# A change to a kernel

A Trainium2 kernel in Tile. Each change is traced through the code before it is run; then its result is given, and at the end why.

## The inputs

From the reference program:

~~~python
D_MODEL = 2048
BATCH = 1
SEQ = 512
DEPTH = 1
HEAD_DIM = 128
CHUNK = 128
A_GROUPS = D_MODEL // 256
D_A = A_GROUPS * HEAD_DIM
ATTN_PATTERNS = ((128, 1), (512, 4), (2048, 16))
HEADS_PER_GROUP = D_MODEL // 512
B_HEADS = HEADS_PER_GROUP * len(ATTN_PATTERNS)
D_B = B_HEADS * HEAD_DIM
D_B_OUT = HEADS_PER_GROUP * HEAD_DIM
D_FF = 4 * D_MODEL
Q_BLOCK = 128
ALIBI_MAX_EXP = 8.0
EPS = 1e-6
SPLITS = (D_A, 2 * D_A, 2 * D_A + D_B, 2 * D_A + 2 * D_B, 2 * D_A + 3 * D_B,
          2 * D_A + 3 * D_B + D_MODEL)
IN_COLS = 2 * D_A + 3 * D_B + 2 * D_MODEL
kernel_name = 'hybrid_gmlp_dilated_attn_gated_block'
_first_inputs = setup_inputs
_narrow_inputs = setup_inputs
~~~

The reference program's inputs, by name, type and shape:

~~~text
x: float32 [1, 512, 2048]
c: float32 [1, 2048]
w_ada: float32 [1, 2048, 12288]
b_ada: float32 [1, 12288]
g_mix: float32 [1, 2048]
w_in: float32 [1, 2048, 10752]
b_in: float32 [1, 10752]
g_v: float32 [1, 1024]
b_v: float32 [1, 1024]
w_s: float32 [1, 8, 128, 128]
b_s: float32 [1, 8, 128]
w_oa: float32 [1, 1024, 2048]
w_ob: float32 [1, 512, 2048]
w_out: float32 [1, 2048, 2048]
g_mlp: float32 [1, 2048]
w1: float32 [1, 2048, 8192]
b1: float32 [1, 8192]
w2: float32 [1, 8192, 2048]
b2: float32 [1, 2048]
g_final: float32 [2048]
~~~

## The kernel

This version passes the check below. Parts that the changes do not touch are left out, as marked.

~~~python
import math
import numpy as np
import concourse.bacc as _bacc
import concourse.bass as bass
import concourse.tile as _tile
from concourse import mybir
from concourse.bass_utils import run_bass_kernel_spmd as _run
from concourse.masks import make_identity
F32 = mybir.dt.float32
F32R = mybir.dt.float32r
AF = mybir.ActivationFunctionType
ALU = mybir.AluOpType
AX = mybir.AxisListType
T = 512
D = 2048
KT = 16
# ... lines 17 to 24 left out
NP = 28
NW = 7
MASKED = 2e38
def _distances():
    i = np.arange(128)
    d = np.full((128, 512), MASKED, np.float64)
    e = i[:, None] + 128 - np.arange(256)[None, :]
    d[:, 0:256] = np.where((e >= 0) & (e <= 128), e, MASKED)
    e = 4 * (i[:, None] - i[None, :])
    d[:, 256:384] = np.where(e >= 0, e * 2.0 ** (-8.0 / 3), MASKED)
    d[:, 384:512] = np.where((e >= 0) & (e % 16 == 0), e * 2.0 ** (-16.0 / 3), MASKED)
    return d.astype(np.float32)
def _body(tc, x, c, w_ada, b_ada, g_mix, w_in, b_in, g_v, b_v, w_s, b_s, w_oa, w_ob, w_out,
          g_mlp, w1, b1, w2, b2, g_final, dist, out):
    nc = tc.nc
    x, c = x[0], c
    w_ada, w_in, w_oa, w_ob, w_out, w1, w2 = (a[0] for a in (w_ada, w_in, w_oa, w_ob, w_out, w1, w2))
    w_s, b_s, out = w_s[0], b_s[0], out[0]
    pe, act, dve, pool = nc.tensor, nc.scalar, nc.vector, nc.gpsimd
    with tc.tile_pool(name="const", bufs=1) as cp, \
            tc.tile_pool(name="pw", bufs=1) as pw, \
            tc.tile_pool(name="ps", bufs=1, space=bass.MemoryType.PSUM) as pp, \
            tc.tile_pool(name="dram", bufs=1, space=bass.MemoryType.DRAM) as dp:
        cnt = [0]
        def nm(s):
            cnt[0] += 1
            return f"{s}_{cnt[0]}"
        pools = {}
        def open_pool(key, side):
            ctx = tc.tile_pool(name=nm(key), bufs=1, side=side, reuse_waits="tile")
            pools[key] = ctx, ctx.__enter__()
# ... lines 56 to 64 stand in the diff
            return pw.tile(shape, F32, name=nm(s), tag="wr", bufs=DEPTH)
        def k4r(s):
            return k4([128, 2, T], s, F32R)
        def f2(s):
            return pools["f2"][1].tile([128, T], F32, name=nm(s), tag="f2", bufs=16)
        def bank(s):
            return pp.tile([128, T], F32, name=nm(s), tag="mm", bufs=6)
        def misc(s):
            return pp.tile([128, T], F32, name=nm(s), tag="ms", bufs=2)
        def small(shape, s, bufs=2):
            return pw.tile(shape, F32, name=nm(s), tag=f"sm{shape[1]}", bufs=bufs)
        raw = {}
# ... lines 77 to 82 stand in the diff
                state["issued"] += 1
                ld = steps[n].get("load")
                if ld is None:
                    continue
                src, shape = ld
                t = k4(shape, "ld") if steps[n].get("own") else wr(shape, "wr")
                if isinstance(src, list):
                    for z, part_src in enumerate(src):
                        nc.sync.dma_start(out=t[:, :, z, :], in_=part_src)
                else:
                    nc.sync.dma_start(out=t, in_=src)
# ... lines 94 to 100 stand in the diff
                    else:
# ... lines 102 to 110 stand in the diff
        def front(n):
            st = steps[n]
            issue_ahead(n)
            if "front" in st:
                st["front"](raw.pop(n, None))
            elif st.get("load") is not None:
                st["hl"] = wsplit(raw.pop(n), st["load"][1])
        def run(look=2):
            n, f, ahead = len(steps), 0, 0
            for j in range(n):
                while f < n:
                    wb = steps[f].get("wb", 0)
                    if f > j and (steps[f].get("seq") or (wb and ahead >= look)):
                        break
                    ahead += wb
                    front(f)
                    f += 1
                if "region" in steps[j]:
                    steps[j]["region"]()
                if "back" in steps[j]:
                    steps[j]["back"](*steps[j].get("hl", ()))
                ahead -= steps[j].get("wb", 0)
            steps.clear()
            raw.clear()
            state["issued"] = 0
        def mm3(ps, wh, wl, a, start, stop):
            pe.matmul(ps, lhsT=wh, rhs=a[:, 0, :], start=start, stop=False)
            pe.matmul(ps, lhsT=wh, rhs=a[:, 1, :], start=False, stop=False)
            pe.matmul(ps, lhsT=wl, rhs=a[:, 0, :], start=False, stop=stop)
        def split(src, dst):
            act.activation(dst[:, 0, :], src, AF.Copy)
            dve.tensor_tensor(dst[:, 1, :], src, dst[:, 0, :].bitcast(F32), op=ALU.subtract)
# ... lines 143 to 155 left out
        gb2 = cp.tile([128, KT], F32, name="gb2")
# ... lines 157 to 159 left out
        region = tc.manual_schedule(engines={mybir.EngineType.Activation, mybir.EngineType.SP})
        region.__enter__()
        rows = lambda ap: ap.rearrange("(k p) -> k p", p=128)
        sa = k4([128, 128], "sa")
# ... lines 164 to 166 left out
        sbt = k4([128, 128], "sbt")
# ... lines 168 to 170 left out
        sct = k4([128, 128], "sct")
# ... lines 172 to 180 left out
        act.activation(warm, cact[:, 0:1], AF.Sqrt, bias=epsc, scale=0.0)
        vec_cols(sbt, vb, 128, 0)
        vec_cols(sct, vc, 80, 0)
        dve.tensor_scalar(b_ada1[:, 0:16], bada_col[:, 16:32], 1.0, None, op0=ALU.add)
        dve.tensor_scalar(b_ada1[:, 16:32], bada_col[:, 64:80], 1.0, None, op0=ALU.add)
        dve.tensor_scalar(qbias, bin_col[:, 16:28], 128.0 ** -0.5, None, op0=ALU.mult)
        def mod_cols(p, sec, j0, n):
            o = mods[:, sec * 16 + j0:sec * 16 + j0 + n]
            if sec in (1, 4):
                g, b = (gmix_col, b_ada1[:, 0:16]) if sec == 1 else (gmlp_col, b_ada1[:, 16:32])
                dve.tensor_tensor(o, p, b[:, j0:j0 + n], op=ALU.add)
                dve.tensor_tensor(o, o, g[:, j0:j0 + n], op=ALU.mult)
            else:
                b = bada_col[:, sec * 16:sec * 16 + 16]
                dve.tensor_tensor(o, p, b[:, j0:j0 + n], op=ALU.add)
            if sec == 5:
                dve.tensor_tensor(gb2[:, j0:j0 + n], o, b2_col[:, j0:j0 + n], op=ALU.mult)
        mod = lambda sec, k: mods[:, sec * 16 + k:sec * 16 + k + 1]
        wav = w_ada.rearrange("(k p) c -> p k c", p=128)
        def col_sums(acc, n):
            o = small([128, 8], "cs", 2)
            for j in range(0, n, 4):
# ... lines 203 to 206 left out
                dve.tensor_reduce(o[:, j:j + m], p[:, :m * 128].rearrange("p (j c) -> p j c", j=m), axis=AX.X, op=ALU.add)
            return o[:, :n]
        def ada_steps(sec, j0, n, own=False):
# ... lines 210 to 213 left out
            for kb in range(0, KT, per):
                per_b = min(per, KT - kb)
                def fr(w, kb=kb, per_b=per_b):
                    for q in range(per_b):
                        kt = kb + q
                        s = cact[:, kt:kt + 1]
                        if kt < 2:
                            box[kt] = k4([128, cols], "acc")
                            dve.tensor_scalar(box[kt], w[:, q, :], s, None, op0=ALU.mult)
                        else:
                            a = box[kt % 2]
                            dve.scalar_tensor_tensor(a, w[:, q, :], s, a, op0=ALU.mult, op1=ALU.add)
                st = dict(load=(wav[:, kb:kb + per_b, sec * D + j0 * 128:sec * D + (j0 + n) * 128],
                                [128, per_b, cols]), own=own, front=fr)
                if kb + per_b == KT:
                    def bk():
                        dve.tensor_tensor(box[0], box[0], box[1], op=ALU.add)
                        mod_cols(col_sums(box[0], n), sec, j0, n)
                    st["back"] = bk
                res.append(st)
# ... lines 234 to 236 left out
        def ada_dual(j0, n):
# ... lines 238 to 240 left out
            for kb in range(0, KT, per):
                def fr(w, kb=kb):
                    for q in range(per):
                        kt = kb + q
                        s = cact[:, kt:kt + 1]
                        if kt < 2:
                            box[kt] = k4([128, 2, n * 128], "acc")
                            dve.tensor_scalar(box[kt], w[:, q], s, None, op0=ALU.mult)
                        else:
                            a = box[kt % 2]
                            dve.scalar_tensor_tensor(a, w[:, q], s, a, op0=ALU.mult, op1=ALU.add)
                st = dict(load=(dual_src(kb, per, j0, n), [128, per, 2, n * 128]), own=True, seq=True, front=fr)
                if kb + per == KT:
                    def bk():
                        a = box[0].rearrange("p z c -> p (z c)")
                        dve.tensor_tensor(a, a, box[1].rearrange("p z c -> p (z c)"), op=ALU.add)
# ... lines 257 to 259 left out
                    st["back"] = bk
                res.append(st)
# ... lines 262 to 270 left out
        xt_d = dp.tile([KT, 128, T], F32, name="xt_d")
        def x_step(r, hf):
            def fr(t):
                xs[r, hf] = t
                if "sq" not in rb:
                    rb["sq"] = k4([128, 1024], "sq")
                act.activation(rb["sq"], t, AF.Square, accum_out=ss[:, r * 2 + hf:r * 2 + hf + 1])
            return dict(load=(xr[r][:, hf * 1024:(hf + 1) * 1024], [128, 1024]), own=True, seq=True, front=fr)
# ... lines 279 to 291 left out
        def x_norm(k):
            if k % 2 == 0:
                xn["t"] = k4([128, 2, T], "xn")
            xn[k] = xn["t"][:, k % 2, :]
            if k < 2:
                dve.tensor_tensor(xn[k], xt[k], rb["ps"], op=ALU.mult)
            else:
                pool.tensor_tensor(xn[k], xt[k], rb["bc"], op=ALU.mult)
            if k == 1:
                rb["bc"] = k4([128, T], "rbc")
                dve.tensor_copy(rb["bc"], rb["ps"])
        def x_stats():
            ssv = ss.rearrange("p (r h) -> p h r", h=2)
            dve.tensor_tensor(rstd, ssv[:, 0], ssv[:, 1], op=ALU.add)
            act.activation(rstd, rstd, AF.Sqrt, bias=epsc, scale=1.0 / D)
            dve.reciprocal(rstd, rstd)
            diag = k4([128, NR, 128], "diag")
            dve.tensor_tensor(diag, ident[:, None, :].to_broadcast([128, NR, 128]),
                              rstd[:, :, None].to_broadcast([128, NR, 128]), op=ALU.mult)
# ... lines 311 to 318 left out
        def make_h(k):
            t = xn[k]
            act.activation(t, t, AF.Identity, bias=mod(0, k), scale=mod(1, k))
# ... lines 322 to 327 left out
        part = {}
        qk = {}
        def qk_evict(h, j, p):
# ... lines 331 to 335 left out
            if j < 3:
                act.activation(o, p, AF.Identity, bias=qbias[:, ct - 16:ct - 15], scale=128.0 ** -0.5)
            else:
                act.activation(o, p, AF.Identity, bias=bin_col[:, ct:ct + 1])
            qk[h, j] = t
        CUTS = (0, 2, 6, 12, 16)
# ... lines 342 to 346 left out
        def start_step(h, k):
            def bk(wh, wl):
                first, last = k in CUTS, k + 1 in CUTS
                for j in range(6):
                    if first:
                        psq[j] = bank("q")
                    mm3(psq[j], wh[:, j, :], wl[:, j, :], hT[k], first, last)
# ... lines 354 to 357 left out
                    if k + 1 == CUTS[1]:
                        qk[h, j] = f2("qk")
                        bias = qbias[:, ct:ct + 1] if j < 3 else bin_col[:, 16 + ct:17 + ct]
# ... lines 361 to 363 left out
                    if k + 1 == CUTS[1]:
                        act.activation(o, p, AF.Identity, bias=bias, scale=sc)
                    else:
                        dve.scalar_tensor_tensor(o, p, sc, o, op0=ALU.mult, op1=ALU.add)
            box = {}
            def fr(r):
                box["hl"] = wsplit(r, [128, 6, 128], pool if h == 0 and k < 12 else dve)
            return (dict(load=(qk_w[k][:, :, h, :], [128, 6, 128]), front=fr, seq=True),
                    dict(back=lambda: bk(*box["hl"]), seq=True))
        vt = {}
        vbox = {}
        def start_v(g, k):
            def bk(wh, wl):
                if k == 0:
                    for q in range(2):
                        vt[g, q] = k4([128, 2, T], "v")
                for r in range(NR):
                    if k in CUTS:
                        vbox[r] = bank("v")
                    for q in range(2):
                        cs = slice(r * 128, (r + 1) * 128) if g == 0 else slice(r, T, NR)
                        ah, al = (hT[k + q][:, z, cs] for z in range(2))
                        first, last = k + q in CUTS, k + q + 1 in CUTS
                        pe.matmul(vbox[r], lhsT=ah, rhs=wh[:, q, :], start=first, stop=False)
                        pe.matmul(vbox[r], lhsT=ah, rhs=wl[:, q, :], start=False, stop=False)
                        pe.matmul(vbox[r], lhsT=al, rhs=wh[:, q, :], start=False, stop=last)
                    if last:
# ... lines 391 to 393 left out
                        else:
                            dve.tensor_tensor(o, vbox[r], o, op=ALU.add)
                        if k + 2 == KT:
                            pool.tensor_tensor(o, o, vbox["b", g], op=ALU.add)
            box = {}
            c0 = C_VV + g * 512
            def fr(t):
                if k + 2 == KT:
                    vbox["b", g] = f2("vbias")
                    nc.sync.dma_start(out=vbox["b", g], in_=b_in[0:1, c0:c0 + 512].to_broadcast([128, T]))
                box["hl"] = wsplit(t, [128, 2, 512])
            return (dict(load=(win_p[:, k:k + 2, c0:c0 + 512], [128, 2, 512]), front=fr, seq=True),
                    dict(back=lambda: bk(*box["hl"]), seq=True))
        def do(f, *a):
            steps.append(dict(back=lambda: f(*a), seq=True))
# ... lines 409 to 413 left out
        steps.extend(ada_dual(0, 1))
        for r in range(NR):
            steps.append(x_step(r, 0))
        do(x_trans, 0)
        do(x_trans, 1)
        for r in range(NR):
            steps.append(x_step(r, 1))
            do(x_trans, 2 + r)
        do(x_stats)
        steps.append(items[0][0])
# ... lines 424 to 431 left out
        def push_block():
            j0, st = blocks.pop(0)
            steps.append(st)
# ... lines 435 to 441 left out
        for i, (h, k) in enumerate(ws):
            while h == 0 and blocks and blocks[0][0] <= k:
# ... lines 444 to 446 left out
            if i + 1 < len(items):
                steps.append(items[i + 1][0])
            steps.append(items[i][1])
            for z in range(10):
                if late:
                    do(*late.pop(0))
            while blocks and tot - len(blocks) < OFF + RATE * (i + 1):
# ... lines 454 to 457 left out
        steps.append(dict(region=lambda: region.__exit__(None, None, None)))
        bg = []
        for sec in (2, 4, 3, 5):
            for j0 in (0, 8):
                bg.extend(ada_steps(sec, j0, 8))
        tick = [0]
        def add(st):
            steps.append(st)
            tick[0] += 0.66
            if bg and tick[0] >= 1:
                tick[0] -= 1
                steps.append(bg.pop(0))
        def ws_tile(col, n_k, wv, acts, epi, kpb=8):
            box = {}
            for kb in range(0, n_k, kpb):
# ... lines 473 to 479 left out
                add(dict(load=(wv[:, kb:kb + kpb, col:col + 128], [128, kpb, 128]), back=bk, wb=1))
# ... lines 481 to 494 left out
        def stat(s):
            return pw.tile([128, 2, 4], F32, name=nm(s), tag="stat", bufs=8)
        def attention(h):
            slope = 2.0 ** (-8.0 * (h + 1) / 12)
            box = {}
            hs = slice(h * 128, (h + 1) * 128)
# ... lines 501 to 564 left out
            def turn(z):
                def bk():
                    s = box["s", z]
                    t = k4([128, 8, 128], "pt")
                    for half in range(2):
# ... lines 570 to 579 left out
                        elif half == 0:
# ... lines 581 to 585 left out
            def values():
# ... lines 587 to 589 left out
                for n in range(NR):
                    for c, kb in enumerate((n - 1, n) if n else (0,)):
                        todo.append((y[:, blk(n)], 0, kb, box["t", 0][:, n * 2 + c]))
                for r in range(NR):
                    for g in (1, 2):
                        todo.append((yr[:, r], g, r, box["t", 1][:, r * 2 + g - 1]))
                for m, (o, g, b, t) in enumerate(todo):
                    pe.matmul(o, lhsT=vt[g, b // 2][:, b % 2, hs], rhs=t, start=m == 0, stop=m == len(todo) - 1,
                              skip_group_check=True)
                yb[h] = k4r("yb")
                split(y, yb[h])
            return [dict(back=f) for f in (local_scores, strided_scores, merge, turn(0), turn(1), values)]
        inter = []
        def spread(sts):
            inter.extend(sts)
        plain_add = add
        def add(st):
            plain_add(st)
            if inter:
                steps.append(inter.pop(0))
        heads = [attention(h) for h in range(HEADS)]
        weave = lambda a, b: [a[0], a[1], b[0], a[2], b[1], a[3], b[2], a[4], a[5], b[3], b[4], b[5]]
        slots = weave(heads[0], heads[1])
        for h in range(2, HEADS):
            for j in range(6):
                ws_tile(C_Q + j * 512 + h * 128, KT, win_p, lambda k: hT[k], lambda p, h=h, j=j: qk_evict(h, j, p))
                steps.append(slots.pop(0))
        slots = weave(heads[2], heads[3])
        vA = {}
        def va_steps(hf):
            box = {}
            for kb in range(8):
                def bk(h, l, kb=kb):
                    if kb == 0:
                        bt = f2("vab")
                        nc.sync.dma_start(out=bt, in_=b_in[0:1, C_V + hf * 512:C_V + (hf + 1) * 512].to_broadcast([128, T]))
# ... lines 626 to 628 left out
                    for n in range(NR):
                        for q in range(2):
                            a = hT[kb * 2 + q]
                            av = [a[:, z, n * 128:(n + 1) * 128] for z in range(2)]
                            first, last = kb == 0 and q == 0, kb == 7 and q == 1
                            pe.matmul(box[n], lhsT=av[0], rhs=h[:, q, :], start=first, stop=False)
                            pe.matmul(box[n], lhsT=av[0], rhs=l[:, q, :], start=False, stop=False)
                            pe.matmul(box[n], lhsT=av[1], rhs=h[:, q, :], start=False, stop=last)
                        if kb == 7:
                            t = f2("va")
                            dve.tensor_tensor(t, box[n], box["b"], op=ALU.add)
                            act.activation(t, t, AF.Gelu_apprx_tanh)
                            vA[n, hf] = t
                add(dict(load=(win_p[:, kb * 2:kb * 2 + 2, C_V + hf * 512:C_V + (hf + 1) * 512], [128, 2, 512]), back=bk, wb=1))
        gm = {}
        def gm_loads():
            w = k4([128, 8, 128], "w_s")
# ... lines 646 to 649 left out
            for nme, src in (("g", g_v), ("b", b_v)):
                t = k4([128, DA], "lnr")
                nc.sync.dma_start(out=t, in_=src[0:1].to_broadcast([128, DA]))
                gm[nme] = t
            bt = k4([128, 8, 128], "bsb")
            nc.sync.dma_start(out=bt, in_=b_s[None].to_broadcast([128, 8, 128]))
            gm["bs"] = bt
        def ws_prep():
            w = gm["w"]
            wt = k4([128, 8, 128], "w_st")
# ... lines 660 to 666 left out
        def ln_stats():
# ... lines 668 to 674 left out
            act.activation(rs, mv.rearrange("p (n t) -> p t n", t=2)[:, 1], AF.Sqrt, bias=epsc)
            dve.reciprocal(rs, rs)
            gm["mv"], gm["rs"] = mv, rs
        def ln_apply(n, hf):
            def bk():
                t, mv, rs = vA[n, hf], gm["mv"], gm["rs"]
                hs = slice(hf * 512, (hf + 1) * 512)
                dve.tensor_scalar(t, t, mv[:, n * 2:n * 2 + 1], rs[:, n:n + 1], op0=ALU.subtract, op1=ALU.mult)
                dve.tensor_tensor(t, t, gm["g"][:, hs], op=ALU.mult)
                dve.tensor_tensor(t, t, gm["b"][:, hs], op=ALU.add)
            return dict(back=bk)
        at = len(steps)
# ... lines 687 to 690 left out
        for st in tail:
            steps.append(st)
            n_w += st.get("wb", 0)
            if st.get("wb") and n_w > 2 and slots:
                steps.append(slots.pop(0))
                if not slots:
                    steps.append(dict(back=gm_loads))
        assert not slots
        steps.append(dict(back=ws_prep))
        steps.append(dict(back=ln_stats))
# ... lines 701 to 703 left out
        def u_epi(g, p):
            us[g] = f2("u")
            act.activation(us[g], p, AF.Gelu_apprx_tanh, bias=bin_col[:, g:g + 1])
        def fv_step(g):
            def bk():
# ... lines 709 to 713 left out
                dve.tensor_tensor(pv, pv, gm["bs"][:, g:g + 1, :].to_broadcast([128, NR, 128]), op=ALU.add)
                dve.tensor_tensor(us[g], p, us[g], op=ALU.mult)
                yA[g] = k4r("ya")
                split(us[g], yA[g])
            return dict(back=bk)
        for pr in range(4):
            ws_pair(C_U + pr * 256, list(range(KT)), win_p, lambda k: hT[k], lambda j, p, pr=pr: u_epi(pr * 2 + j, p))
            spread([fv_step(pr * 2), fv_step(pr * 2 + 1)])
# ... lines 722 to 724 left out
        def gate_tile(d):
            box = {}
            def ga(p):
                box["s"] = k4([128, 2, T], "sg")
                act.activation(box["s"][:, 0], p, AF.Sigmoid, bias=bin_col[:, 52 + d:53 + d])
            def gb(p):
                act.activation(box["s"][:, 1], p, AF.Sigmoid, bias=bin_col[:, 68 + d:69 + d])
            def oa(p):
                mg[d] = f2("mg")
                dve.tensor_tensor(mg[d], p, box["s"][:, 0], op=ALU.mult)
            def ob(p):
                s = box["s"][:, 1]
                dve.tensor_tensor(s, p, s, op=ALU.mult)
                pool.tensor_tensor(mg[d], mg[d], s, op=ALU.add)
# ... lines 739 to 745 left out
        x1 = {}
# ... lines 747 to 750 left out
        steps.append(dict(back=mg_split))
        wout_p = w_out.rearrange("(k p) c -> p k c", p=128)
        sq_box = {}
        def add_square(t, d, n):
            s = k4([128, T], "sq")
            act.activation(s, t, AF.Square)
            if d == 0:
                sq_box[n] = s
            else:
                pool.tensor_tensor(sq_box[n], sq_box[n], s, op=ALU.add)
        def x1_load(pr):
            for d in (pr * 2, pr * 2 + 1):
                x1[d] = f2("x1")
                nc.sync.dma_start(out=x1[d], in_=xt_d[d])
        x1_d = dp.tile([KT // 2, 128, 2, T], F32, name="x1_d")
        def x1_epi(d, p):
            t = x1[d]
            dve.scalar_tensor_tensor(t, p, mod(2, d), t, op0=ALU.mult, op1=ALU.add)
            nc.gpsimd.dma_start(out=x1_d[d // 2, :, d % 2, :], in_=t)
            add_square(t, d, "m")
        HALF = [slice(0, 256), slice(256, 512)]
        def mm3h(ps, wh, wl, a, start, stop, hs):
            kw = dict(skip_group_check=True)
            pe.matmul(ps, lhsT=wh, rhs=a[:, 0, hs], start=start, stop=False, **kw)
            pe.matmul(ps, lhsT=wh, rhs=a[:, 1, hs], start=False, stop=False, **kw)
            pe.matmul(ps, lhsT=wl, rhs=a[:, 0, hs], start=False, stop=stop, **kw)
        h2 = {}
        rs2 = {}
        def norm2(hf, sq):
            p = misc("ms2")[:, 0:256]
            pe.matmul(p, lhsT=ones, rhs=sq_box["m"][:, HALF[hf]], start=True, stop=False)
            for i, t in enumerate(sq):
                pe.matmul(p, lhsT=ones, rhs=t, start=False, stop=i == 1)
            r = k4([128, 256], "rs2")
            with tc.high_priority():
                act.activation(r, p, AF.Sqrt, bias=epsc, scale=1.0 / D)
                dve.reciprocal(r, r)
            rs2[hf] = r
        def make_h2(k, hf):
            t = x1[k][:, HALF[hf]]
            dve.tensor_tensor(t, t, rs2[hf], op=ALU.mult)
            act.activation(t, t, AF.Identity, bias=mod(3, k), scale=mod(4, k))
            if hf == 0:
                h2[k] = k4r("h2")
            split(t, h2[k][:, :, HALF[hf]])
        for pr in range(7):
            steps.append(dict(back=lambda pr=pr: x1_load(pr)))
            ws_pair(pr * 256, list(range(KT)), wout_p, lambda k: mh[k], lambda j, p, pr=pr: x1_epi(pr * 2 + j, p))
        steps.append(dict(back=lambda: x1_load(7)))
        steps.extend(bg)
        bg.clear()
        wlast = {}
        def wout_split(d, kb):
            def fr(r):
                h, l = (k4([128, 8, 128], n, F32R) for n in ("wlh", "wll"))
                act.activation(h, r, AF.Copy)
                dve.tensor_tensor(l, r, h.bitcast(F32), op=ALU.subtract)
                wlast[d, kb // 8] = h, l
            return fr
        def wout_last():
            act.activation(warm, x1[13][:, 0:1], AF.Sqrt, bias=epsc, scale=0.0)
            for hf, hs in enumerate(HALF):
                sq = []
                for d in (14, 15):
                    p = bank("w")[:, 0:256]
                    for k in range(KT):
                        h, l = wlast[d, k // 8]
                        mm3h(p, h[:, k % 8, :], l[:, k % 8, :], mh[k], k == 0, k == KT - 1, hs)
                    t = x1[d][:, hs]
                    with tc.high_priority():
                        dve.scalar_tensor_tensor(t, p, mod(2, d), t, op0=ALU.mult, op1=ALU.add)
                        sq.append(k4([128, 256], "sq"))
                        act.activation(sq[-1], t, AF.Square)
                    nc.gpsimd.dma_start(out=x1_d[d // 2, :, d % 2, hs], in_=t)
# ... lines 825 to 828 left out
        for d in (14, 15):
            for kb in (0, 8):
                steps.append(dict(load=(wout_p[:, kb:kb + 8, d * 128:(d + 1) * 128], [128, 8, 128]), front=wout_split(d, kb)))
        steps.append(dict(back=wout_last))
        w1_p = w1.rearrange("(k p) c -> p k c", p=128)
        w2_p = w2.rearrange("(k p) c -> p k c", p=128)
        hid = {}
        hs_d = dp.tile([2, 128, SF // 2, 2, T], F32, name="hs_d")
        hid_d = dp.tile([NP, 128, 7, 2, 256], F32, name="hid_d")
        def hid_epi(f, p):
            t = xk([128, 2, T], "hid_t")
            act.activation(t[:, 0], p, AF.Relu, bias=b1_col[:, f:f + 1])
            dve.tensor_tensor(t[:, 1], t[:, 0], t[:, 0], op=ALU.mult)
            hd = k4r("hid")
# ... lines 843 to 845 left out
        def to_rows(d, rs):
            if d == 0:
                for r in range(NR):
                    for z in range(2):
                        nat[r, z] = k4([128, 1024], "nat")
            p = misc("nt")
            for r in rs:
                pe.transpose(p[:, r * 128:(r + 1) * 128], x1[d][:, r * 128:(r + 1) * 128], ident)
# ... lines 854 to 860 left out
        def fin_stats(hf, sq):
            p = bank("msf")
            for z in range(3):
                for i in range(2):
                    r = hf * 2 + i
                    t = sq[z - 1][:, i * 128:(i + 1) * 128] if z else sq_box["f"][:, r * 128:(r + 1) * 128]
                    pe.matmul(p[:, i:i + 1], lhsT=t, rhs=ones[:, 0:1], start=z == 0 and i == 0, stop=z == 2,
                              skip_group_check=True)
            rf = small([128, 2], "rf", 2)
            act.activation(rf, p[:, 0:2], AF.Sqrt, bias=epsc, scale=1.0 / D)
            dve.reciprocal(rf, rf)
            return rf
        def fin_out(hf, rf):
            ov = out.rearrange("(r i) d -> i r d", r=NR)
            for z in range(2):
                for i in range(2):
                    r = hf * 2 + i
                    for q in range(2):
                        t = nat[r, z][:, q * 512:(q + 1) * 512]
                        if q:
                            act.activation(t, t, AF.Copy, scale=rf[:, i:i + 1])
                        else:
                            dve.tensor_scalar(t, t, rf[:, i:i + 1], None, op0=ALU.mult)
                        nc.sync.dma_start(out=ov[:, r, z * 1024 + q * 512:z * 1024 + (q + 1) * 512], in_=t)
        def fin_last():
            act.activation(warm, x1[13][:, 0:1], AF.Sqrt, bias=epsc, scale=0.0)
            sq = []
            def tile(d, hf):
                p = bank("w")[:, 0:256]
                h, l = wfin[d]
                for k in range(SF // 2):
                    mm3h(p, h[:, k, :], l[:, k, :], hid["t"][:, k], k == 0, k == SF // 2 - 1, HALF[hf])
                t = x1[d][:, HALF[hf]]
                dve.scalar_tensor_tensor(t, p, mod(5, d), t, op0=ALU.mult, op1=ALU.add)
                sq.append(k4([128, 256], "sq"))
                act.activation(sq[-1], t, AF.Square)
                dve.tensor_scalar(t, t, gfin_col[:, d:d + 1], None, op0=ALU.mult)
            def post(hf):
# ... lines 899 to 905 left out
            post(0)
            tile(15, 1)
            post(1)
        box4 = {}
        def mm_w1(kb, hf, h, l):
            hs = slice(0, T) if hf is None else HALF[hf]
            for j in range(4):
                if kb == 0 and hf == 0:
                    box4[j] = bank("w")
                for q in range(2):
                    k = kb * 2 + q
                    mm3h(box4[j][:, hs], h[:, q, j * 128:(j + 1) * 128], l[:, q, j * 128:(j + 1) * 128], h2[k],
                         k == 0 and hf == 0, k == KT - 1, hs)
# ... lines 919 to 930 left out
                        mm_w1(b, 1, *box4["w", b])
                if kb > 1:
                    for q in range(2):
                        make_h2(kb * 2 + q, 1)
                    mm_w1(kb, None, h, l)
            return bk
        for kb in range(8):
            steps.append(dict(load=(w1_p[:, kb * 2:kb * 2 + 2, 0:512], [128, 2, 512]), back=first_w1(kb), wb=1))
        Ta, Tb, T4f = {}, {}, {}
        def h2_forms(q):
            b11, b12 = (x1[2 * q][:, hs] for hs in HALF)
            b21, b22 = (x1[2 * q + 1][:, hs] for hs in HALF)
            if q % 4 == 0:
                T4f[q // 4] = k4([128, 4, 256], "t4f")
            if q % 2 == 0:
                Tb[q // 2] = k4([128, 2, 2, 256], "t2", F32R)
            Ta[q] = k4([128, 2, 2, 256], "t13", F32R)
            t = xk([128, 4, 256], "tf")
            dve.tensor_tensor(t[:, 0], b11, b12, op=ALU.subtract)
            dve.tensor_tensor(t[:, 1], b22, b12, op=ALU.subtract)
            dve.scalar_tensor_tensor(t[:, 2], t[:, 0], -1.0, b22, op0=ALU.mult, op1=ALU.subtract)
            dve.scalar_tensor_tensor(T4f[q // 4][:, q % 4], t[:, 2], -1.0, b21, op0=ALU.mult, op1=ALU.subtract)
            for o, i in ((Ta[q], t[:, 0:2]), (Tb[q // 2][:, q % 2:q % 2 + 1], t[:, 2:3])):
                act.activation(o[:, :, 0], i, AF.Copy)
                dve.tensor_tensor(o[:, :, 1], i, o[:, :, 0].bitcast(F32), op=ALU.subtract)
        def h2_t4(q):
            split(T4f[q // 4][:, q % 4], h2[2 * q][:, :, HALF[1]])
        def h2_form(j, q):
            if j in (0, 6):
                return h2[2 * q][:, :, HALF[j // 6]]
# ... lines 961 to 971 stand in the diff
                    w, parts = units[u]["load"]
                    r = pools["raw"][1].tile([128, 2 * w, 256], F32, name=nm("raw"), tag="raw", bufs=2)
                    at = 0
                    for src, m in parts:
                        nc.sync.dma_start(out=r[:, at:at + m, :], in_=src)
                        at += m
                    box["raw", u] = r
            def front_of(u, j):
                def fr(_):
                    w = units[u]["load"][0]
                    if j == 0:
                        if u == 0:
                            fetch(0)
                        fetch(u + 1)
                        units[u]["begin"]()
# ... lines 987 to 1044 stand in the diff
                dve.tensor_tensor(g[:, :, 1], src, g[:, :, 0].bitcast(F32), op=ALU.subtract)
                nc.gpsimd.dma_start(out=hid_d[n, :, k0:k1], in_=g.bitcast(F32))
            def forms_a():
                y = box["y"]
                t = box["t"] = wr([128, 4, 256], "ht")
                dve.tensor_tensor(t[:, 0:2], y[:, 1::2], y[:, 0:1].to_broadcast([128, 2, 256]), op=ALU.subtract)
                part(y[:, 2:4], 1, 3)
# ... lines 1052 to 1064 stand in the diff
        at = len(steps)
        for f in pairs:
            ws_pair(f * 128, list(range(KT)), w1_p, lambda k: h2[k], lambda j, p, f=f: hid_epi(f + j, p))
        std = steps[at:]
        del steps[at:]
        todo = list(range(8))
        for i, st in enumerate(std):
            steps.append(st)
            if i < 6:
                for z in range(2 if i % 3 == 0 else 1):
                    steps.append(dict(back=lambda q=todo.pop(0): h2_forms(q)))
            if i == 5:
                def to_raw():
                    close_pool("f2")
# ... lines 1079 to 1088 stand in the diff
            nc.sync.dma_start(out=win[n].bitcast(F32), in_=hid_d[n])
        def hid_back(z):
# ... lines 1091 to 1120 stand in the diff
            c, m = u // 8, u % 8
            kps = [7 * c + i if i <= m else (7 * c - 7 + i) % NP for i in range(NW)]
            rows = lambda k0, n, pr: w2_p[:, SF + 2 * k0:SF + 2 * (k0 + n), pr * 256:pr * 256 + 256]
            cut = min(m + 1, NW)
            parts = [(rows(kps[0], cut, m), 2 * cut)]
# ... lines 1126 to 1132 stand in the diff
            def tap(j, x):
# ... lines 1134 to 1159 stand in the diff
        for pr in range(7):
            ws_pair(pr * 256, list(range(SF // 2, SF)), w2_p, lambda k: hid["t"][:, k - SF // 2],
                    lambda j, p, pr=pr: t_epi(pr, j, p))
            if pr > 0:
                for d in (pr * 2 - 2, pr * 2 - 1):
                    steps.append(dict(back=lambda d=d: to_rows(d, range(NR))))
# ... lines 1166 to 1172 stand in the diff
                if d == 15:
                    fin_last()
            return bk
# ... lines 1176 to 1183 stand in the diff
    arrays = {n: np.ascontiguousarray(inputs[n]) for n in _NAMES}
    arrays["dist"] = _distances()
    nc = _bacc.Bacc("TRN2", target_bir_lowering=False, num_devices=1, dynamic_dma_scratch_size=4096)
    aps = {n: nc.dram_tensor(f"in_{n}_dram", a.shape, mybir.dt.from_np(a.dtype), kind="ExternalInput").ap()
           for n, a in arrays.items()}
    aps["out"] = nc.dram_tensor("out_0_dram", (1, T, D), F32, kind="ExternalOutput").ap()
    with _tile.TileContext(nc) as tc:
        _body(tc, **aps)
    r = _run(nc, [{f"in_{n}_dram": a for n, a in arrays.items()}], core_ids=[0])
    return r.results[0]["out_0_dram"]
~~~

## The check

Each version is built for the chip and then run in the instruction-level simulator with its race detector on. The run must end, and the outputs must be finite and agree with the reference within bounds. A version can fail by a data race, a semaphore race, a deadlock, NaN or inf, wrong values, a read of memory that it has not written, or a refusal by the build. The simulator fills memory that was never written with NaN and refuses most reads of bytes that still belong to an earlier tile. Tile gives a tile its slot at its first write; tiles of one tag take their slots in the order in which the code first writes them, while other ready work may be reordered; a deadlock over slots is found when the kernel is built.

## Change 1, to the kernel above

~~~diff
--- before.py
+++ after.py
@@ -56,9 +56,12 @@
         def close_pool(key):
             pools.pop(key)[0].__exit__(None, None, None)
         open_pool("sb", "left")
+        open_pool("edge", "right")
+        pools["edge"][1].tile([128, 8], F32, name="edge")
         open_pool("f2", "right")
+        k4_bufs = [32]
         def k4(shape, s, dt=F32):
-            return pools["sb"][1].tile(shape, dt, name=nm(s), tag="k4", bufs=32)
+            return pools["sb"][1].tile(shape, dt, name=nm(s), tag="k4", bufs=k4_bufs[0])
         def xk(shape, s, dt=F32):
             return pw.tile(shape, dt, name=nm(s), tag="xk", bufs=3)
         def wr(shape, s):
@@ -77,6 +80,7 @@
         steps = []
         state = dict(issued=0)
         DEPTH, OWN = 4, 8
+        depth = [DEPTH]
         def issue(upto):
             while state["issued"] < min(upto, len(steps)):
                 n = state["issued"]
@@ -94,7 +98,7 @@
                 raw[n] = t
         def issue_ahead(n):
             m, k, o = n, 0, 0
-            while m < len(steps) and k < DEPTH and o < OWN and not (m > n and steps[m].get("nopre")):
+            while m < len(steps) and k < depth[0] and o < OWN and not (m > n and steps[m].get("nopre")):
                 if steps[m].get("load") is not None:
                     if steps[m].get("own"):
                         o += 1
@@ -102,9 +106,9 @@
                         k += 1
                 m += 1
             issue(m)
-        def wsplit(r, shape, low=None):
-            h = pw.tile(shape, F32R, name=nm("wh"), tag="wh", bufs=3)
-            l = pw.tile(shape, F32R, name=nm("wl"), tag="wl", bufs=3)
+        def wsplit(r, shape, low=None, shift=0):
+            h, l = (pw.tile([128, 1056], F32R, name=nm(s), tag=s, bufs=3)[:, shift:shift + shape[1] * shape[2]]
+                    .rearrange("p (a b) -> p a b", a=shape[1]) for s in ("wh", "wl"))
             act.activation(h, r, AF.Copy)
             (low or dve).tensor_tensor(l, r, h.bitcast(F32), op=ALU.subtract)
             return h, l
@@ -961,11 +965,18 @@
             if j in (1, 5):
                 return h2[2 * q + 1][:, :, HALF[j // 5]]
             return Tb[q // 2][:, q % 2] if j == 2 else Ta[q][:, j - 3]
-        post = []
+        late_ops = []
         def flush(n=99):
-            for z in range(min(n, len(post))):
-                post.pop(0)()
-        def product_units(units, after=()):
+            for z in range(min(n, len(late_ops))):
+                late_ops.pop(0)()
+        def mm_low_last(x, h, l, forms, first):
+            kw = dict(skip_group_check=True)
+            for i, a in enumerate(forms):
+                pe.matmul(x, lhsT=h[:, i, :], rhs=a[:, 0], start=first and i == 0, stop=False, **kw)
+                pe.matmul(x, lhsT=h[:, i, :], rhs=a[:, 1], start=False, stop=False, **kw)
+            for i, a in enumerate(forms):
+                pe.matmul(x, lhsT=l[:, i, :], rhs=a[:, 0], start=False, stop=i == len(forms) - 1, **kw)
+        def product_units(units):
             box = {}
             def fetch(u):
                 if u < len(units):
@@ -987,58 +998,74 @@
                         r = box.pop(("raw", u)).rearrange("p (q z) (h c) -> p z h q c", z=2, h=2)
                         box["abcd"] = [r[:, z, h] for h in range(2) for z in range(2)]
                     a, b, c, d = box["abcd"]
-                    if j == 2:
-                        box["s1"], box["s2"] = wr([128, w, 128], "s1"), wr([128, w, 128], "s2")
+                    if j == 0:
+                        box["s1"] = wr([128, w, 128], "s1")
                         dve.tensor_tensor(box["s1"], c, d, op=ALU.add)
+                    if j == 1:
+                        box["s2"] = wr([128, w, 128], "s2")
                         dve.tensor_tensor(box["s2"], box["s1"], a, op=ALU.add)
+                    if j == 3:
+                        dve.tensor_tensor(c, c, a, op=ALU.add)
                     if j == 4:
-                        dve.tensor_tensor(c, c, a, op=ALU.add)
-                    if j == 5:
                         dve.tensor_tensor(box["s2"], box["s2"], b, op=ALU.add)
                     s = (a, b, box.get("s2"), box.get("s1"), c, box.get("s2"), d)[j]
-                    box["hl", u, j] = wsplit(s, [128, w, 128])
+                    box["hl", u, j] = wsplit(s, [128, w, 128], shift=16)
                 return fr
             def back_of(u, j):
                 def bk():
                     un = units[u]
                     w = un["load"][0]
+                    flush(1)
                     h, l = box.pop(("hl", u, j))
                     key = (0, 1, 0, 2, 0, 2, 0)[j]
                     first = j in (0, 1, 3)
                     if first:
                         box["x", key] = bank("x")[:, 0:256]
                     x = box["x", key]
-                    for i in range(w):
-                        mm3h(x, h[:, i, :], l[:, i, :], un["form"](j, i), first and i == 0, i == w - 1, slice(0, 256))
+                    mm_low_last(x, h, l, [un["form"](j, i) for i in range(w)], first)
                     un["tap"](j, x)
-                    flush(1)
                 return bk
             for u in range(len(units)):
                 for j in range(7):
                     late = u == len(units) - 1 and j > 4
                     steps.append(dict(front=front_of(u, j), back=back_of(u, j), wb=1, nopre=not late))
+        forms = {}
+        def t4s(q0, q1):
+            for q in range(q0, q1) if not forms.get("t4", 0) > q0 else ():
+                h2_t4(q)
+            forms["t4"] = max(q1, forms.get("t4", 0))
         def w1_unit(n):
             f = SF + 2 * n
             box = {}
             def begin():
                 box["y"] = xk([128, 4, 256], "y")
+            def relu(z, b, scale=1.0):
+                act.activation(box["y"][:, z], box["y"][:, z], AF.Relu, bias=b, scale=scale)
+            def square(z0, z1):
+                act.activation(box["y"][:, z0:z1], box["y"][:, z0:z1], AF.Square)
             def tap(j, x):
                 y = box["y"]
                 b0, b1_ = (b1_col[:, f + z:f + z + 1] for z in range(2))
                 if j in (0, 2, 3):
                     act.activation(y[:, (1, 0, 0, 3)[j]] if j != 2 else y[:, 0], x, AF.Copy)
+                if j in (1, 4, 5):
+                    z = (1, 3, 0)[(1, 4, 5).index(j)]
+                    dve.tensor_tensor(y[:, z], x, y[:, z], op=ALU.add)
+                if j == 0:
+                    late_ops.append(lambda: forms[n - 2]["c"]() if n > 1 else t4s(0, 2))
                 elif j == 1:
-                    dve.tensor_tensor(y[:, 1], x, y[:, 1], op=ALU.add)
+                    late_ops.append(lambda: relu(1, b0))
+                elif j == 2:
+                    late_ops.append(lambda: prev["a"]() if n else t4s(2, 5))
+                elif j == 3:
+                    late_ops.append(lambda: prev["b"]() if n else t4s(5, 8))
                 elif j == 4:
-                    dve.tensor_tensor(y[:, 3], x, y[:, 3], op=ALU.add)
+                    late_ops.append(lambda: relu(3, b1_, -1.0))
                 elif j == 5:
-                    dve.tensor_tensor(y[:, 0], x, y[:, 0], op=ALU.add)
-                    act.activation(y[:, 3], y[:, 3], AF.Relu, bias=b1_, scale=-1.0)
+                    late_ops.append(lambda: [relu(0, b0), square(0, 2)])
                 else:
                     act.activation(y[:, 2], x, AF.Relu, bias=b1_, scale=-1.0)
-                    act.activation(y[:, 0:2], y[:, 0:2], AF.Relu, bias=b0)
-                    act.activation(y, y, AF.Square)
-                    post.extend([forms_a, forms_b, forms_c, forms_d])
+                    late_ops.append(lambda: square(2, 4))
             def part(src, k0, k1):
                 g = k4([128, k1 - k0, 2, 256], "g", F32R)
                 act.activation(g[:, :, 0], src, AF.Copy)
@@ -1052,13 +1079,13 @@
             def forms_b():
                 y, t = box["y"], box["t"]
                 dve.scalar_tensor_tensor(t[:, 2], t[:, 0], -1.0, y[:, 3], op0=ALU.mult, op1=ALU.subtract)
+                dve.scalar_tensor_tensor(t[:, 3], t[:, 2], -1.0, y[:, 2], op0=ALU.mult, op1=ALU.subtract)
                 part(y[:, 1:2], 0, 1)
             def forms_c():
-                y, t = box["y"], box["t"]
-                dve.scalar_tensor_tensor(t[:, 3], t[:, 2], -1.0, y[:, 2], op0=ALU.mult, op1=ALU.subtract)
-                part(t[:, 0:2], 3, 5)
-            def forms_d():
+                part(box["t"][:, 0:2], 3, 5)
                 part(box["t"][:, 2:4], 5, 7)
+            prev = forms.get(n - 1)
+            forms[n] = dict(a=forms_a, b=forms_b, c=forms_c)
             return dict(load=(8, [(w1_p[:, :, f * 128:f * 128 + 256], KT)]), begin=begin, tap=tap, form=h2_form)
         pairs = (4, 6)
         std = []
@@ -1079,10 +1106,15 @@
                     open_pool("raw", "right")
                 steps.append(dict(back=to_raw))
         assert not todo
-        steps.append(dict(back=lambda: post.extend([lambda q=q: [h2_t4(q), h2_t4(q + 4)] for q in range(4)])))
+        order = []
+        def into_order():
+            order.append(tc.manual_schedule(engines={mybir.EngineType.Activation, mybir.EngineType.DVE, mybir.EngineType.PE}))
+            order[0].__enter__()
+            depth[0] = 2
+        steps.append(dict(back=into_order))
         product_units([w1_unit(n) for n in range(NP)])
         win = {}
-        xb = {}
+        xp = {}
         ng = cp.tile([128, KT], F32, name="ng")
         def load_kp(n):
             win[n] = pools["win"][1].tile([128, 7, 2, 256], F32R, name=nm("hw"), tag="hw", bufs=8)
@@ -1091,30 +1123,38 @@
             t = pools["raw"][1].tile([128, SF // 2, 2, T], F32R, name=nm("hs"), tag="raw", bufs=2)
             nc.sync.dma_start(out=t.bitcast(F32), in_=hs_d[z])
             return t
-        def x_in(key, pr):
-            xb[key] = xk([128, 2, T], "xp")
-            nc.sync.dma_start(out=xb[key], in_=x1_d[pr])
-        def x_out(key, pr):
-            nc.gpsimd.dma_start(out=x1_d[pr], in_=xb.pop(key))
+        def x_in(pr):
+            if pr < 3:
+                t = xk([128, 2, T], "xp")
+            elif pr < 7:
+                t = pools["xw"][1].tile([128, 2, T], F32, name=nm("xp"), tag="xw", bufs=4)
+            else:
+                t = wr([128, 2, T], "xp")
+            nc.gpsimd.dma_start(out=t, in_=x1_d[pr])
+            for j in range(2):
+                d = pr * 2 + j
+                x1[d] = t[:, j]
+            xp[pr] = t
         def to_window():
+            depth[0] = DEPTH - 1
+            hid["s"] = hid_back(0)
             flush()
+            forms[NP - 2]["c"]()
+            for z in "abc":
+                forms[NP - 1][z]()
             close_pool("sb")
+            open_pool("xw", "left")
             open_pool("win", "left")
             dve.tensor_scalar(ng, mods[:, 80:96], -1.0, None, op0=ALU.mult)
-            hid["s"] = hid_back(0)
-            x_in(("s", 0), 0)
+            for pr in range(8):
+                x_in(pr)
             for n in [0] + list(range(NP - 6, NP)):
                 load_kp(n)
         steps.append(dict(back=to_window))
         def s_epi(pr, j, p):
-            x = xb["s", pr]
-            if j == 0 and pr < 7:
-                x_in(("s", pr + 1), pr + 1)
             d = pr * 2 + j
-            act.activation(x[:, j], x[:, j], AF.Identity, bias=gb2[:, d:d + 1])
-            dve.scalar_tensor_tensor(x[:, j], p, mod(5, d), x[:, j], op0=ALU.mult, op1=ALU.add)
-            if j:
-                x_out(("s", pr), pr)
+            act.activation(x1[d], x1[d], AF.Identity, bias=gb2[:, d:d + 1])
+            dve.scalar_tensor_tensor(x1[d], p, mod(5, d), x1[d], op0=ALU.mult, op1=ALU.add)
         for pr in range(8):
             ws_pair(pr * 256, list(range(SF // 2)), w2_p, lambda k: hid["s"][:, k], lambda j, p, pr=pr: s_epi(pr, j, p))
         def w2_unit(u):
@@ -1126,7 +1166,6 @@
             if cut < NW:
                 parts.append((rows(kps[cut], NW - cut, m), 2 * (NW - cut)))
             def begin():
-                x_in(u, m)
                 nc_, nm_ = (u + 1) // 8, (u + 1) % 8
                 if u + 1 < 32 and nm_ < 7:
                     load_kp(7 * nc_ + nm_)
@@ -1134,26 +1173,20 @@
                 d = 2 * m
                 o, hs, s = ((0, 0, 1), (0, 0, 1), (0, 1, 1), (1, 1, -1), (1, 1, -1), (0, 1, 1), (1, 0, -1))[j]
                 g = mod(5, d + o) if s > 0 else ng[:, d + o:d + o + 1]
-                def go(o, hs, g):
-                    t = xb[u][:, o, HALF[hs]]
-                    dve.scalar_tensor_tensor(t, x, g, t, op0=ALU.mult, op1=ALU.add)
-                go(o, hs, g)
-                if j == 6:
-                    x_out(u, m)
+                t = xp[m][:, o, HALF[hs]]
+                dve.scalar_tensor_tensor(t, x, g, t, op0=ALU.mult, op1=ALU.add)
             return dict(load=(NW, parts), begin=begin, tap=tap, form=lambda j, i: win[kps[i]][:, (0, 1, 5, 3, 4, 2, 6)[j]])
         w2_units = [w2_unit(u) for u in range(32)]
         product_units(w2_units)
         def to_tail():
+            hid["t"] = hid_back(1)
+            order[0].__exit__(None, None, None)
             close_pool("win")
+            k4_bufs[0] = 28
             open_pool("sb", "left")
-            hid["t"] = hid_back(1)
-            x_in(("t", 0), 0)
         steps.append(dict(back=to_tail))
         def t_epi(pr, j, p):
             d = pr * 2 + j
-            if j == 0:
-                x_in(("t", pr + 1), pr + 1)
-            x1[d] = xb["t", pr][:, j]
             dve.scalar_tensor_tensor(x1[d], p, mod(5, d), x1[d], op0=ALU.mult, op1=ALU.add)
             add_square(x1[d], d, "f")
             dve.tensor_scalar(x1[d], x1[d], gfin_col[:, d:d + 1], None, op0=ALU.mult)
@@ -1166,7 +1199,6 @@
         def w2_keep(d):
             def bk(h, l):
                 wfin[d] = h, l
-                x1[d] = xb["t", 7][:, d % 2]
                 for e in (12, 13):
                     if d == 15:
                         to_rows(e, range(NR))
@@ -1176,8 +1208,8 @@
         for d in (14, 15):
             steps.append(dict(load=(w2_p[:, SF // 2:SF, d * 128:(d + 1) * 128], [128, SF // 2, 128]), back=w2_keep(d), wb=1))
         run()
-        close_pool("sb")
-        close_pool("raw")
+        for key in ("sb", "xw", "raw", "edge"):
+            close_pool(key)
 _NAMES = ("x", "c", "w_ada", "b_ada", "g_mix", "w_in", "b_in", "g_v", "b_v", "w_s", "b_s", "w_oa", "w_ob",
           "w_out", "g_mlp", "w1", "b1", "w2", "b2", "g_final")
 def kernel(**inputs):
~~~

### Trace

1. Hunks, in order.
- Pools: an `edge` pool on the right, below `f2`; the `k4` count becomes variable (32, later 28).
- `issue_ahead`: reads `depth[0]` instead of `DEPTH`.
- `wsplit`: `wh`/`wl` tiles become [128,1056] with a `shift`.
- `post` is renamed `late_ops`. `mm_low_last` reorders the PE passes. The sums `s1`, `s2`, `c+a` move to j = 0, 1, 3, 4.
- `w1_unit`: ReLU, square and hid forms are spread over later backs.
- `into_order`: a manual schedule for ACT, DVE and PE, with depth 2.
- `x_in`: all eight x1 tiles stay resident (3 `xk`, 4 `xw`, 1 `wr`). The `xb`/`x_out` round trips are removed.
- `to_window`, `to_tail` and the final pool closing follow that.

2. Space. `sb` held 32 × 4096 = 131072 B. In the window, `xw` is 4 × 4096 = 16384 and `win` is 8 × 14336 = 114688, together 131072. In the tail, 16384 + 28 × 4096 = 131072. This part of the left side never grows. `raw` (2 × 16384) equals `f2` (16 × 2048). Real growth is 6 × 128 = 768 B for `wh`/`wl`, plus the small edge tile. The constants are partly left out, so no total can be formed. Left stack: `sb`; then `xw`,`win`; then `xw`,`sb`. Right stack: `edge`,`f2`; then `edge`,`raw`. The closing order `("sb", "xw", "raw", "edge")` respects both.

3. `wsplit` bounds. The largest printed shape is 1024 elements ([128,8,128] and [128,2,512]). With shift 16 the end is 1040, within 1056. Both writes and all reads use the same slice. An fp32 offset of 64 B is element-aligned.

4. Are the sums still right? The operands are (a, b, s2, s1, c, s2, d). s1 = c+d at j=0; s2 = s1+a at j=1, used at j=2. At j=3 `c` becomes c+a after s1 has already been formed, and j=3 splits s1. At j=4 s2 gains b while `c` is split; j=5 splits s2. These are the old values, and s2's first split (j=2) precedes its update. The stale `box.get("s2")` at j=0 is not selected.

5. PSUM. `mm_low_last` has start only when `first and i == 0`, and key 0 continues over j = 0, 2, 4, 6. The Trainium skill's PSUM page says a matmul without `first_mm` adds where the bit is set; the first matmul writes all 256 columns. Each unit has its own bank tile per key, so no other `first_mm` clears it. Only the order of summation changes.

6. Timing of late operations. `run` holds two weighted fronts, so front j+1 precedes back j. Each back pops one operation and its tap appends one, so an operation runs in the next back. Unit n: j=1 adds to y1, ReLU of y1 in back 2; j=4 adds to y3, ReLU in back 5; j=5 adds to y0, ReLU and square(0,2) in back 6; j=6 writes y2, square(2,4) in back 0 of n+1. `a`(n) runs in back 3 of n+1 and `b`(n) in back 4, after all squares. `c`(n) runs in back 1 of n+2. Every y index is squared exactly once. The `if j in (1, 4, 5)` block precedes the separate if-chain, so no tap is lost.

7. Ends of that chain. Unit 0: `t4s(0,2)` in back 1, (2,5) in back 3, (5,8) in back 4. Reading `h2[2q]` HALF[1] happens at j=6, so it is written in time. Unit 1 calls `t4s(0,2)` with t4 = 8 > 0, so nothing runs twice. Unit 27 runs c(25), a(26), b(26). `to_window` flushes square(2,4) of 27, then runs c(26) and a, b, c of 27. All 28 rows of `hid_d` get parts 0–7: 1:3 in a, 0:1 in b, 3:7 in c. Does c(n) find t[:, 3]? It moved into `forms_b`, which runs earlier.

8. `wr` slots (4) under in-order DVE and ACT. The steady sequence is s1(n), s2(n), ht(n-1), s1(n+1), s2(n+1). s1(n+1) needs ht(n-2), last read by c(n-2) in back 1 of unit n, earlier in program order. s2(n+1) needs s1(n), split at j=3. ht(n) needs s2(n), split at j=5. None waits forward.

9. Leaving w1. Only j = 5, 6 of unit 27 lack `nopre`, so front(27,4) issues two S loads at depth 2. Then ht(26) is written in back 3: live are s2(27), L0, L1, ht(26), exactly four. L2 is issued by the front of S1 after s2's last split. In `to_window`, ht(27) can take L0's slot and xp7 can take L1's, both already split; c(26) and c(27) then free the ht tiles. Depth 3 gives xp7 + L2 + L3 + L4 = 4. Allocation is from a free pool, so the long-held xp7 merely removes one slot.

10. Leaving w2. front(31,4) issues three T loads while xp7 and s2(31) live. L2 waits on the sync queue for s2's last split in front 5. Does that split need anything behind L2 on sync? Its sources are SBUF sums, and `wh`/`wl` slots come from PE backs whose `win` tiles are loaded already. `hid_back(1)` behind L2 is needed only by T backs. No cycle.

11. `xk` and `k4`. y(n-1) is last read by b in back 4 of unit n, so three slots suffice. `x_in` for pr 0–2 takes them after the last forms are emitted; no printed tail line asks for another `xk`. `k4` in w1 holds 16 + 8 + 4 + 2 = 30; two remain for `g`, four after T4f ends in unit 0. The printed tail uses nat (8) and squares, below 28.

12. `raw`: `hid_back(0)` takes raw(26)'s slot while raw(27) is read. fetch(0) can take raw(27)'s; fetch(1) waits for `hid["s"]`, whose S weight loads were issued earlier on sync. `hid_back(1)` takes raw(30)'s slot.

13. x1 data. `x_in` reads all of `x1_d`, stored in the w_out phase through a tracked DRAM tile, before `s_epi` uses it. `xp[m][:, o, HALF]` and `x1[d] = t[:, j]` are the same bytes, so S, w2 and T accumulate in place: gb2 once, S once, four w2 passes, T once. d = 14, 15 live in the `wr` tile, so removing the `w2_keep` assignment loses nothing. The removed `x_out` stores have no remaining reader.

14. The edge tile is never written or read, so no NaN comes from it. How the builder treats such a tile is not shown. `order[0].__exit__` comes before the `win` pool closes, while `late_ops` is empty.

15. Weighing. No printed line gives a wrong value, unordered access or slot cycle. The riskiest new access is the long-lived x tile in `wr`, closed by `depth[0] = DEPTH - 1` and by `depth[0] = 2` before it. Residual risk is the 768 B of growth and the untouched edge tile. The forecast is a pass.

Verdict before the run: it passes the check (chance of passing: 86 in 100).

### Result

The version passed the check. It also gave the right result on a Trainium2 chip.

## Why change 1 passed

A near version deadlocked:

~~~text
DeadlockException: Deadlock detected!
Tile xp_2387_17183 (needed by I-17184, InstDMACopy from kernel.py::1132) is waiting for a slot of tag 'xk' of pool 'pw' (bufs=3); all of that tag's slots are held by xp_2386_17181, y_2317_16621, y_2342_16859.
Tile raw_2430_17451 (needed by I-17452, InstDMACopy from kernel.py::987) is waiting for a slot of tag 'raw' of pool 'raw_1641' (bufs=2); all of that tag's slots are held by hs_2376_17142, raw_2316_16619.
Tile wr_2360_17001 (needed by I-17002, InstDMACopy from kernel.py::97) is waiting for a slot of tag 'wr' of pool 'pw' (bufs=4); all of that tag's slots are held by s2_2346_16893, wr_2357_16995, wr_2358_16997, wr_2359_16999.
[cut]
~~~

From that version to this one:

~~~diff
--- before.py
+++ after.py
@@ -1111,4 +1111,5 @@
             order.append(tc.manual_schedule(engines={mybir.EngineType.Activation, mybir.EngineType.DVE, mybir.EngineType.PE}))
             order[0].__enter__()
+            depth[0] = 2
         steps.append(dict(back=into_order))
         product_units([w1_unit(n) for n in range(NP)])
~~~

The tightest place is the four `wr` slots at the end of the w1 units. Only the last two steps of unit 27 lack `nopre`, so `front(27, 4)` already fetches S weights. With `depth[0] = 2` these are two loads, issued while `s2` of unit 27 lives. Back 3 then runs `prev["a"]`, which writes `ht` of unit 26, so the four slots are exactly `s2`, two loads and `ht`.

The near version keeps depth 4 and issues four loads there. The message shows this: `wr_2360_17001` waits while `s2_2346_16893`, `wr_2357_16995`, `wr_2358_16997` and `wr_2359_16999` hold the tag. The fourth load stands before `ht` in the tag's order. It needs `s2` freed, whose last split is in front 5. The low half of that split (the subtract into `l`) reads `s2` on DVE and stands there behind the write of `ht`, in the code order that the manual schedule keeps. The message is cut and does not print `ht`'s wait, so that link is likely, read from the code. The `xk` and `raw` entries are later tiles, likely blocked behind this cycle.

The deciding rule is the one stated under "The check": tiles of one tag are first written in code order. The near version gave no program.

The trace in hindsight. The forecast was right. Step 9 decided it: with depth 2, `s2(27), L0, L1, ht(26), exactly four`; the recount agrees, and depth 4 would put four loads ahead of `ht(26)`. Step 15 names the same line, though it ties it to the long-lived x tile, which is not among the holders of `wr` in the message. Recounted: 768 B, 131072 B on each left layout, 30 `k4` tiles in w1, and one late operation appended and one popped per back. Steps 2, 11 and 14 left doubts: the space total, tail users of `xk` and `k4` in left-out lines, and the unwritten edge tile. The passing build and simulation settle these for the checker, and the stated chip result was right.

To carry over. When weight prefetch shares a tag with temporaries of engines held in code order, and a next temporary is written behind the loads and before the oldest is freed, count at the last step before the prefetch opens: live temporaries, plus loads at the current depth, plus that next temporary, against `bufs`.
